# A change to a kernel

A Trainium2 kernel in Tile. Each change is traced through the code before it is run; then its result is given, and at the end why.

## The inputs

From the reference program:

~~~python
D_MODEL = 1024
BATCH = 1
SEQ = 2048
DEPTH = 1
CTX_LEN = 256
GRID_W = 64
N_MIXERS = 4
GROUP_W = D_MODEL // N_MIXERS
HEADS = 4
HEAD_V = GROUP_W // HEADS
HEAD_QK = HEAD_V // 2
N_DIR = 2
D_FF = 4 * D_MODEL
N_MOD = 6
CHUNK = 64
EPS = 1e-6
GN_EPS = 64e-5
M_INIT = -1e30
ML_SIZES = (HEADS * HEAD_QK, HEADS * HEAD_QK, GROUP_W, GROUP_W, N_DIR * HEADS, N_DIR * HEADS)
RW_DECAY_LORA = 64
RW_ICLR_LORA = 64
RW_GATE_LORA = 128
RW_DECAY_SCALE = math.exp(-0.5)
RW_SIZES = (GROUP_W, GROUP_W, GROUP_W, RW_DECAY_LORA, RW_ICLR_LORA, RW_GATE_LORA)
GLA_GATE_LORA = 16
GLA_LOGIT_NORM = 16.0
GL_SIZES = (HEADS * HEAD_QK, HEADS * HEAD_QK, GROUP_W, GLA_GATE_LORA, GROUP_W)
GD_CONV = 3
GD_SIZES = (3 * GROUP_W, GROUP_W, N_DIR * HEADS, N_DIR * HEADS)
ML_W = sum(ML_SIZES)
RW_W = sum(RW_SIZES)
GL_W = sum(GL_SIZES)
GD_W = sum(GD_SIZES)
P_IN = ML_W + RW_W + GL_W + GD_W
kernel_name = 'hybrid_mlstm_rwkv7_gla_gdn_prefix_block'
_first_inputs = setup_inputs
~~~

The reference program's inputs, by name, type and shape:

~~~text
x: float32 [1, 2048, 1024]
c: float32 [1, 1024]
ctx: float32 [1, 256, 1024]
c_ctx: float32 [1024]
ada_w: float32 [1, 1024, 6144]
ada_b: float32 [1, 6144]
norm1_w: float32 [1, 1024]
norm2_w: float32 [1, 1024]
w_in: float32 [1, 1024, 3632]
w_out: float32 [1, 1024, 1024]
ml_ig_b: float32 [1, 2, 4]
ml_fg_b: float32 [1, 2, 4]
ml_norm_w: float32 [1, 256]
rw_mu_prev: float32 [1, 1024]
rw_mu_next: float32 [1, 1024]
rw_w0: float32 [1, 2, 256]
rw_w_up: float32 [1, 2, 64, 256]
rw_a0: float32 [1, 2, 256]
rw_a_up: float32 [1, 2, 64, 256]
rw_g_up: float32 [1, 128, 256]
rw_k_k: float32 [1, 256]
rw_k_a: float32 [1, 256]
rw_r_k: float32 [1, 256]
rw_gn_w: float32 [1, 256]
rw_gn_b: float32 [1, 256]
gl_gate_up: float32 [1, 2, 16, 128]
gl_gate_b: float32 [1, 2, 128]
gl_norm_w: float32 [1, 256]
gd_conv_w: float32 [1, 3, 3, 768]
gd_a_log: float32 [1, 2, 4]
gd_dt_bias: float32 [1, 2, 4]
gd_norm_w: float32 [1, 256]
mlp_w1: float32 [1, 1024, 4096]
mlp_w2: float32 [1, 4096, 1024]
final_norm_w: float32 [1024]
~~~

## The kernel

This version passes the check below. Parts that the changes do not touch are left out, as marked.

~~~python
# ... lines 1 to 3 stand in the diff
import numpy as np
import concourse.bass as bass
import concourse.tile as tile
from concourse import mybir
F32 = mybir.dt.float32
F32R = mybir.dt.float32r
BF16 = mybir.dt.bfloat16
I32 = mybir.dt.int32
AF = mybir.ActivationFunctionType
ALU = mybir.AluOpType
AX = mybir.AxisListType
# ... lines 15 to 17 left out
L = 2304
NCTX = 256
NCH = 36
KT = 8
# ... lines 22 to 28 left out
KEEP = [None, "R", "R", "L", "L", None]
HAVE = [(), (), ("R",), (), ("L",), ("L", "R")]
PARTS = [(0, 1), (2,), (3,), (4,), (5,)]
TM = (6, 18, 20, 24, 26)
QT = (4, 5, 9, 11, 14, 16, 22)
# ... lines 34 to 37 left out
def host_constants():
# ... lines 39 to 43 left out
    for d in range(2):
        inc, st = incl[d].astype(np.float32), strict[d].astype(np.float32)
        c[f"rwmask{d}"] = np.tile(np.concatenate([inc, st, st, inc], 1), (2, 1))
        c[f"neg{d}"] = np.tile(np.where(incl[d], 0, -1e30).astype(np.float32), (2, 1))
        c[f"inc{d}"] = np.tile(inc.astype(np.int32), (2, 1))
# ... lines 49 to 59 left out
    c["first"] = fr
# ... lines 61 to 66 left out
def _fm(v):
    return np.ascontiguousarray(v.reshape(-1, 128).T)
def host_layout(I):
    f = {k: np.asarray(v) for k, v in I.items()}
    A = {}
    A["xT"] = np.concatenate([f["ctx"][0], f["x"][0]], 0).T.reshape(KT, 128, L)
# ... lines 73 to 75 left out
    A["ada"] = np.stack([aw.reshape(KT, 128, 48, 128).transpose(2, 1, 0, 3).reshape(48, 128, 1024)[b] if by_pe(b)
                         else aw.T.reshape(48, 128, 1024)[b] for b in range(48)])
# ... lines 78 to 80 left out
    ML, RW, GL, GD = 0, 784, 1808, 2592
    p32 = np.arange(128).reshape(2, 2, 32).transpose(1, 0, 2).reshape(-1)
    seq = np.r_[0:128]
    grp = [GD + 256 + seq, GD + 384 + seq, GD + 512 + seq, GD + 640 + seq, GD + seq, GD + 128 + seq,
# ... lines 85 to 89 left out
    pairs = [np.concatenate([grp[i].reshape(2, 64), grp[i + 1].reshape(2, 64)], 1).reshape(-1) for i in TM]
    A["wp"] = np.stack([w[:, g].reshape(2, 4, 128, 256).transpose(0, 2, 1, 3).reshape(2, 128, KT, 128) for g in pairs])
    A["wg"] = np.stack([w[:, g].reshape(KT, 128, 128).transpose(1, 0, 2) for i, g in enumerate(grp)
# ... lines 93 to 106 left out
    for r, (a, b) in enumerate(CHUNKS):
        for i, k in enumerate(("ml_ig_b", "ml_fg_b", "gd_a_log", "gd_dt_bias")):
# ... lines 109 to 114 left out
    A["ggb"] = np.ascontiguousarray(f["gl_gate_b"][0][:, p32].T)
# ... lines 116 to 120 left out
    A.update({"k_" + k: v for k, v in host_constants().items()})
# ... lines 122 to 124 left out
ORDER = mybir.DependencyInfo(mybir.DependencyClass.NoSync, mybir.DependencyReason.DATA)
SL = [slice(0, 64), slice(64, 128)]
C3 = "p (c t) -> p c t"
class Bank:
    def __init__(self, t):
        self.t, self.last = t, {}
class Kern:
    def __init__(self, ctx, tc, A, out):
        self.ctx, self.tc, self.nc, self.A, self.out = ctx, tc, tc.nc, A, out
        nc = self.nc
        self.V, self.S, self.G, self.T, self.DQ = nc.vector, nc.scalar, nc.gpsimd, nc.tensor, nc.sync
    def tt(self, o, a, b, op, e=None):
        return (e or self.V).tensor_tensor(out=o, in0=a, in1=b, op=op)
    def ts(self, o, a, s1, op0, s2=None, op1=None, e=None):
        if op1 is None:
            return (e or self.V).tensor_scalar(o, a, s1, None, op0)
        return (e or self.V).tensor_scalar(o, a, s1, s2, op0, op1)
    def stt(self, o, a, s, b, op0, op1):
        return self.V.scalar_tensor_tensor(o, a, s, b, op0, op1)
    def act(self, o, a, f, scale=1.0, bias=0.0, accum=None):
        if accum is not None:
            return self.S.activation(o, a, f, bias=bias, scale=scale, accum_out=accum)
        return self.S.activation(o, a, f, bias=bias, scale=scale)
    def dma(self, o, i, q=None):
        return (q or self.DQ).dma_start(out=o, in_=i)
    def dmas(self, o, i, ax=1):
        for k in range(o.shape[ax]):
            ix = (slice(None),) * ax + (k,)
            self.dma(o[ix], i[ix])
    def grp(self, t, par, mms):
        for k, (o, l, r) in enumerate(mms):
            i = self.T.matmul(o, l, r, start=k == 0, stop=k == len(mms) - 1)
            if k == 0:
                p = t.last.get(par)
# ... lines 159 to 164 stand in the diff
        return Bank(pool.tile([128, 512], F32, tag=tag, name=nm, bufs=bufs))
    def mm(self, o, l, r, start=True, stop=True):
        return self.T.matmul(o, l, r, start=start, stop=stop)
    def tr(self, o, i, n=128):
        b, m = i.base_partition(), i.shape[1]
        I = self.ident[b:b + n, b:b + n]
        if m < 128:
            return self.T.matmul(o, i, I, start=True, stop=True)
        return self.T.transpose(o, i, I)
    def inv_sqrt(self, o, m, t):
        self.tt(o, m, self.mhalf[:o.shape[0], :o.shape[1]], ALU.pow, e=self.G)
# ... lines 176 to 191 left out
    def consts(self):
# ... lines 193 to 206 left out
        self.first = v["k_first"]
# ... lines 208 to 214 left out
        self.dma(self.rgn.rearrange("p x f d -> p (x f d)"), A["rgn"].to_broadcast([128, 512]))
# ... lines 216 to 227 left out
    def scratch(self):
# ... lines 229 to 233 left out
        for r, (t0, n) in enumerate(ROUNDS):
# ... lines 235 to 239 left out
            mk(f"rows{r}", (2, nch, 2, 2, 5, 64))
# ... lines 241 to 252 left out
    def fill(self):
# ... lines 254 to 257 left out
        for ft in range(2):
            c = 256 + 129 * ft
            for par, p in enumerate(SL):
                self.dma(X["tm"][:, :, par, c:c + 1].rearrange("c t o -> t c o"), one[p, :NCH].unsqueeze(2))
        zb = z[:, :520].unsqueeze(1).to_broadcast([128, 4, 520])
# ... lines 263 to 266 left out
    def silu_small(self, p, o, x, nm):
# ... lines 268 to 272 left out
        self.V.reciprocal(n, e)
        self.tt(o, x, n, ALU.mult)
    def phase0(self):
# ... lines 276 to 279 left out
        with self.tc.tile_pool(name="p0", bufs=1) as p:
            cr = p.tile([16, 128], F32, name="crow")
            self.dma(cr, self.A["crow"])
            self.silu_small(p, self.sc.rearrange("p j k -> p (j k)"), self.vec["cfm"].rearrange("p j k -> p (j k)"), "a")
            self.silu_small(p, cr, cr, "b")
            self.dma(self.X["sc"], cr)
# ... lines 286 to 288 left out
    def cond(self, j, tag, bufs):
        t = (self.sp if tag[:2] == "s_" else self.pp).tile([128, 1024], F32, tag=tag, name="cond", bufs=bufs)
        self.dma(t, self.X["sc"].rearrange("(j k) d -> j (k d)", j=2)[j:j + 1].to_broadcast([128, 1024]))
        return t
    def mod_pe(self, bk, b, w=None):
        if w is None:
# ... lines 295 to 297 left out
        self.grp(bk, 0, [(bk.t[:, 2 * b:2 * b + 2], w[:, k], self.sc[:, :, k]) for k in range(KT)])
    def mod_ve(self, b, js, w=None, rest=None):
        if w is None:
            w = self.sp.tile([128, 1024], F32, tag="s_x", name="adaw", bufs=self.sb["s_x"])
        self.dma(w, self.A["ada"][b])
        for j, c in js:
            o = w if j == js[-1][0] else rest
            self.V.scalar_tensor_tensor(o, w, 1.0, c, ALU.mult, ALU.mult, accum_out=self.modv[:, b, j:j + 1])
    def mod_bias(self, lo, hi, nj):
        m = self.modv[:, lo:hi, 0:nj]
        self.tt(m, m, self.adab[:, lo:hi].unsqueeze(2).to_broadcast([128, hi - lo, nj]), ALU.add)
    def first_mods(self):
        c = self.cp
        bk = self.bank(self.pd, "pd", "ps_mod")
        js = [(j, self.cond(j, t, 1)) for j, t in enumerate(("s_b", "s_x"))]
        bufs = [self.wst.tile([128, 1024], F32, tag=t, name="adaw", bufs=self.wb) for t in ("wst", "whi", "wlo") for _ in range(2)]
        for t in ("hh", "hl"):
# ... lines 315 to 319 left out
        for k in range(KT):
            for b in (k, 8 + k):
                w = bufs.pop(0)
                if w is None:
# ... lines 324 to 331 left out
            self.V.tensor_copy(m[:, :, k - 1], bk.t[:, 0:32].rearrange("p (x k j) -> p x k j", x=2, j=2)[:, :, k - 1])
            m = m[:, :, k - 1:k + 1]
            ab = self.adab[:, 0:16].rearrange("p (x k) -> p x k", x=2)[:, :, k - 1:k + 1]
            self.tt(m, m, ab.unsqueeze(3).to_broadcast([128, 2, 2, 2]), ALU.add)
# ... lines 336 to 354 left out
    def psum(self, nm, tag="pp"):
        return self.ps.tile([128, 512], F32, tag=tag, name=nm, bufs=self.pb[tag])
    def inv_rms(self, src, n, o):
# ... lines 358 to 369 left out
        for i in range(nb):
            self.mm(bk[:bs, 2 * i:2 * i + 2], o[:, bs * i:bs * i + bs], self.ones)
# ... lines 372 to 375 left out
        self.act(rb, rs[:bs, :nb].unsqueeze(2).to_broadcast([bs, nb, 128]), AF.Copy)
        pr = self.psum("ps_rb", "pc")
        for i in range(nb):
            self.rms_last = self.tr(pr[:, bs * i:bs * i + bs], rb[:, i], bs).ins.name
        self.act(o, pr[:, :n], AF.Copy)
        yield
    def tokens(self, parts):
        o, l = 0, []
        for r in parts:
            l.append((r,) + ROUNDS[r] + (o,))
# ... lines 386 to 390 left out
    def round_rms(self, parts, keep=False):
        l, w = self.tokens(parts)
        self.rbr = self.pp.tile([128, 512], F32, tag="rbr", name="rbr", bufs=1)
        def src(k):
            if keep and k >= 6:
# ... lines 396 to 399 left out
            if not keep:
                return x, x
            self.kept.append(x)
# ... lines 403 to 407 left out
    def make_h(self, parts):
        l, w = self.tokens(parts)
        hh = self.hp.tile([128, KT, 512], F32R, tag="hh", name="hh")
        hl = self.hp.tile([128, KT, 512], F32R, tag="hl", name="hl")
        for k in range(KT):
# ... lines 413 to 422 left out
            self.act(hh[:, k, :w], x, AF.Copy)
            self.tt(hl[:, k, :w], x, hh[:, k, :w].bitcast(F32), ALU.subtract)
        self.hT = hh, hl
        self.cols = {r: slice(o, o + n) for r, _, n, o in l}
        self.cols[None] = slice(0, w)
    def load_w(self, src, m=128, lo=None):
        w = self.wst.tile([128, KT, m], F32, tag="wst", name="w_f", bufs=self.wb)
        self.dma(w, src)
        hi = self.wst.tile([128, KT, m], F32R, tag="whi", name="w_hi", bufs=self.wb)
        self.act(hi, w, AF.Copy)
        wl = self.wst.tile([128, KT, m], F32R, tag="wlo", name="w_lo", bufs=self.wb)
        self.tt(wl, w, hi.bitcast(F32), ALU.subtract, e=lo)
        return hi, wl
    def dense(self, o, pairs, start=True, stop=True):
        n = len(pairs)
        first = None
        for k, (ah, al, bh, bl) in enumerate(pairs):
            m = self.mm(o, ah, bh, start and k == 0, False)
            first = first or m
            self.mm(o, ah, bl, False, False)
            self.mm(o, al, bh, False, stop and k == n - 1)
        return first
    def fm_tile(self, i, r=None, m=128):
# ... lines 446 to 450 left out
        both = r == 1 and i not in QT
        c = self.cols[None if both else r]
        hh, hl = self.hT
# ... lines 454 to 458 left out
    def tm_pair(self, i, r=None):
# ... lines 460 to 468 left out
        for o in range(0, self.cols[None].stop, 256):
            b = self.bank(self.pd, "pd", "ps_z")
            for a in range(2):
                t = slice(o + 128 * a, o + 128 * a + 128)
                mms = []
                for k in range(KT):
                    hh, hl = (h[:, k, t] for h in self.hT)
# ... lines 476 to 499 left out
        for par in range(2):
            self.tm_put(st[:, :, par], dst[:, :, 1 - par], n)
    def to_tm(self, src, dst, f0):
        nch = src.shape[1] // 64
        ps = self.psum("ps_tm")
        st = self.t2("tm")
# ... lines 506 to 547 left out
    def gd_scalars(self, r):
# ... lines 549 to 560 left out
        rows = self.gp.tile([128, 3, 64], F32, tag="gs_rows", name="gs_rows", bufs=1)
# ... lines 562 to 581 left out
        tot, st = mk("tot", 4), mk("st", 4)
        for d in range(2):
            sl = SL[d]
# ... lines 585 to 603 left out
    def col_out(self, r, d, f0, srcs):
# ... lines 605 to 607 left out
        ps = self.psum("ps_col", "pc")[:, :3 * np_].rearrange("p (k r) -> p k r", k=3)
# ... lines 609 to 611 left out
        st = self.gp.tile([128, 8, 3, 2], F32, tag="gs_cols", name="gs_cols", bufs=2)[:, :nch]
        for par, p in enumerate(SL):
            h = 2 * nch * par
            self.act(st[p], ps[p, :, h:h + 2 * nch].rearrange("p k (f c) -> p c k f", f=2), AF.Copy)
        for par, p in enumerate(SL):
# ... lines 617 to 619 left out
    def gd_conv(self, r, wi, ti):
        ps = self.fm_tile(wi, r)
# ... lines 622 to 651 left out
                self.G.tensor_copy(img[:, 0:2, 1:65], self.gcar["L"][ti].rearrange(r2, b=64))
            if "R" in HAVE[r]:
                self.G.tensor_copy(img[:, n0 + nn:n0 + nn + 2, 1:65], self.gcar["R"][ti].rearrange(r2, b=64))
# ... lines 655 to 692 left out
    def tm_tiles(self, i, chunks, dst, f0, fill, r=None):
        banks = self.tm_pair(i, r)
        st = self.t4("tm").rearrange("p (i r w) -> p i r w", r=2, w=128)
# ... lines 696 to 721 left out
        for ft in range(2):
# ... lines 723 to 730 left out
        for ft in range(2):
# ... lines 732 to 740 left out
    def rw_mix(self, r, wi, ti, own=None):
        c0, mp, mn = self.rc0[:, ti:ti + 1], self.vec["mup"][:, ti:ti + 1], self.vec["mun"][:, ti:ti + 1]
        ps = self.fm_tile(wi, r)
# ... lines 744 to 748 left out
        p0 = 64 if s0 > a else 1
# ... lines 750 to 756 left out
            self.G.tensor_copy(zb[:, 0:65], self.rcar["L"][ti])
        if "R" in HAVE[r]:
            self.G.tensor_copy(zb[:, n0 + nn:n0 + nn + 65], self.rcar["R"][ti])
# ... lines 760 to 767 left out
    def rw_round(self, r, *between):
        hasq = r > 0
# ... lines 770 to 778 left out
        for ft in range(2):
# ... lines 780 to 797 left out
    def rw_group(self, r, ft, c0, c1, k, kk, wa, rr, v, gl):
        X = self.X
        hasq = r > 0
# ... lines 801 to 808 left out
        for d in range(2):
# ... lines 810 to 843 left out
            ke = self.t2("ke").rearrange("p (a c t) -> p a c t", a=2, t=64)[:, :, :nc_]
# ... lines 845 to 849 left out
            st = self.t2("st").rearrange("p (i r x w) -> p i r x w", r=2, x=2, w=64)
# ... lines 851 to 857 left out
        for i, b in enumerate(ws):
            t = slice(a0 + 64 * b, a0 + 64 * b + 128)
            self.tr(pv[:, 0, i], v[:, t])
            if hasq:
                self.mm(pv[:, 1, i], gl[:, t], self.rgup[:, fs])
# ... lines 863 to 865 left out
        if not hasq:
# ... lines 867 to 870 left out
        for i, b in enumerate(ws):
            self.mm(pb[:, 2 * i:2 * i + 2], kts[0][:, 64 * b:64 * b + 128], self.headsel)
        bo = self.small(4, "bon")
        self.V.tensor_copy(bo, pb[:, 0:4])
        bo = bo.rearrange("p (i r) -> p i r", r=2).unsqueeze(3).to_broadcast([128, 2, 2, 64])
        g = pv[:, 1]
        gw, gb = (self.rgn[:, x, ft:ft + 1].to_broadcast([128, 2, 128]) for x in range(2))
# ... lines 878 to 884 left out
    def ml_round(self, r):
        X = self.X
        t0, n = ROUNDS[r]
        cs = slice(t0 // 64, (t0 + n) // 64)
        nc_ = n // 64
        if r:
            q = self.t4("mq").rearrange("p (c x t) -> p c x t", x=2, t=64)[:, :nc_]
            ps = self.fm_tile(16, r)
            for x in range(2):
                self.act(q[:, :, x], ps.rearrange(C3, t=64), AF.Identity, scale=self.pairq[:, x:x + 1])
# ... lines 895 to 903 left out
    def ml_scalars(self, r):
# ... lines 905 to 916 left out
        for d in range(2):
            self.scan_add(b[SL[d]], fg[SL[d]], self.rm64, d == 1)
        self.tt(fg, fg, self.first, ALU.add)
        rv = lambda t, d: t[SL[d], ::-1] if d else t[SL[d]]
        for d in range(2):
            self.V.tensor_tensor_scan(rv(m, d), rv(fg, d), rv(ig, d), -1e30, ALU.add, ALU.max)
        self.tt(ig, b, ig, ALU.subtract)
        for k, t in enumerate((b, ig, m)):
            self.dma(X[f"msc{r}"][k], t)
        for d in range(2):
            e0 = 0 if d else 63
            for k, t in enumerate((b, m)):
                o = X[f"mce{r}"][d, k].rearrange("h c -> (h c)").unsqueeze(1)
                self.dma(o, t[64 * d:64 * d + np_, e0:e0 + 1])
    def ml_final(self, d, r):
# ... lines 932 to 938 left out
        if d in self.mcar:
            self.V.tensor_copy(me[:, 0:1], self.mcar[d])
# ... lines 941 to 943 left out
        self.V.tensor_tensor_scan(me[:, 1:nch + 1], rv(ce[:, 0]), rv(ce[:, 1]), me[:, 0:1], ALU.add, ALU.max)
        car = self.kp.tile([4, 1], F32, tag=f"mf_car{d}", name="mf_car", bufs=2)
        self.V.tensor_copy(car, me[:, nch:nch + 1])
        self.mcar[d] = car
        ot = self.gp.tile([4, 3, 8], F32, tag="mf_ot", name="mf_ot", bufs=2)[:, :, :nch]
        self.V.tensor_copy(rv(ot[:, 0]), me[:, 0:nch])
# ... lines 950 to 954 left out
        for x in range(4):
            self.dma(self.fs[d][32 * x:32 * x + 32, c0:c0 + nch], X["m_fs"][d, x:x + 1, c0:c0 + nch].to_broadcast([32, nch]))
        np_ = 4 * nch
        c2 = self.gp.tile([32, 2], F32, tag="mf_c2", name="mf_c2", bufs=2)[:np_]
        self.dma(c2.unsqueeze(2), X[f"mm0{r}"][d].rearrange("k h c -> (h c) k").unsqueeze(2))
        tl = lambda nm: self.gp.tile([32, 64], F32, tag=nm, name=nm, bufs=1)[:np_]
        bi, m, ee = (tl(x) for x in ("mf_bi", "mf_m", "mf_ee"))
        re = self.gp.tile([32, 2, 64], F32, tag="mf_re", name="mf_re", bufs=1)[:np_]
        b = tl("mf_b")
        for k, t in enumerate((b, bi, m)):
            self.dma(t, X[f"msc{r}"][k, 64 * d:64 * d + np_])
        self.stt(m, b, c2[:, 0:1], m, ALU.add, ALU.max)
        self.tt(re[:, 0], b, m, ALU.subtract)
        self.act(re[:, 1], re[:, 0], AF.Exp, bias=c2[:, 0:1])
# ... lines 969 to 971 left out
        self.row_out(r, d, 1, re[:, 0:1], 0)
        self.row_out(r, d, 4, re[:, 1:2], 0)
        self.finals.add((d, r))
        self.col_out(r, d, 326, [bi, ee, m])
    def gl_round(self, r):
        X = self.X
        t0, n = ROUNDS[r]
        cs = slice(t0 // 64, (t0 + n) // 64)
# ... lines 980 to 985 left out
        k = self.pair(r, n, "lk", "b2", self.b2)
# ... lines 987 to 990 left out
        for d in range(2):
            x, e = self.t2("lx")[:, :n], self.t2("le")[:, :n]
            ps = self.psum("ps_gg")
            self.mm(ps[:, :n], self.ggup[32:48, d], self.gz[32:48, self.cols[r]])
            self.act(x, ps[:, :n], AF.Identity, bias=self.vec["ggb"][:, d:d + 1])
# ... lines 996 to 1003 left out
            self.tt(c3(x), G3[:, :, end:end + 1].to_broadcast(bc), G3, ALU.subtract)
# ... lines 1005 to 1010 left out
            self.tt(c3(e), G3, G3[:, :, mid:mid + 1].to_broadcast(bc), ALU.subtract)
# ... lines 1012 to 1014 left out
            for h in range(0, nc_, 4):
                w = min(4, nc_ - h)
                y = self.t4("lq2").rearrange("p (c i x t) -> p c i x t", i=2, x=2, t=64)[:, :w]
                for i, u in enumerate((x, G)):
# ... lines 1019 to 1021 left out
                for i, o in enumerate((self.slot(d, 4), self.slot(d, 11))):
# ... lines 1023 to 1029 left out
    def common_pools(self):
        def pool(n, **kw):
            return self.ctx.enter_context(self.tc.tile_pool(name=n, **kw))
# ... lines 1033 to 1036 left out
    def phase_pools(self, es, n, lb, pb, *more):
        def pool(k, **kw):
            return es.enter_context(self.tc.tile_pool(name=n + k, reuse_waits="tile", **kw))
        self.lb, self.pb = lb, pb
        self.sb = {"s_b": 1, "s_x": 1, "x4": 2}
        self.ps = pool("ps", bufs=1, space=PSUM)
# ... lines 1043 to 1056 left out
    def round_(self, i, rw_done):
# ... lines 1058 to 1063 left out
        def first(r):
# ... lines 1065 to 1068 left out
        yield from self.together([first(r) for r in parts])
# ... lines 1070 to 1081 left out
    def solve(self, units, tags, fe):
        X, R = self.X, range
# ... lines 1084 to 1088 left out
        def find():
# ... lines 1090 to 1098 left out
            for j in R(31):
# ... lines 1100 to 1102 left out
                self.tt(o, bt[:, j, j + 1:32].unsqueeze(2).to_broadcast([np_, ni, nc_]),
                        xt[:, j, 0:nc_].unsqueeze(1).to_broadcast([np_, ni, nc_]), ALU.mult, e=fe)
# ... lines 1105 to 1108 left out
        prep = [lambda u=u, d=d, c0=c0: self.solve_prep(d, c0, sN[u], sv(0), sv(1)) for u, (d, c0) in enumerate(units)]
        post = [lambda u=u, d=d, c0=c0: self.solve_post(d, c0, sN[u], sD[u], sT[u], sv(0), sv(1))
                for u, (d, c0) in enumerate(units)]
        return prep, [find], post
    def solve_prep(self, d, c0, sN, A, B):
        X, R = self.X, range
# ... lines 1115 to 1121 left out
        for par in R(2):
            two = any(a <= c0 < b - 1 for a, b in CHUNKS)
            for c in ([slice(0, 2)] if two else [slice(0, 1), slice(1, 2)]):
                n = c.stop - c.start
                i = self.bg_of(c0 + c.start, d, par)[:, 0:n].rearrange("f c k t -> f (c k t)").unsqueeze(0)
                self.dma(gr[SL[par], :, c].rearrange("p f c k t -> p f (c k t)"), i.to_broadcast([64, 2, 128 * n]))
        gc = self.sp.tile([128, 12], F32, tag="gc", name="gc", bufs=2).rearrange("p (c k f) -> p c k f", c=2, k=3)
        for par in R(2):
            self.dma(gc[SL[par]].rearrange("p c k f -> p c (k f)"), X["tm"][c0:c0 + 2, :, 1 - par, self.td[d] + 320:self.td[d] + 326].rearrange("c t w -> t c w"))
        row = lambda k: gr[:, :, :, k].rearrange("p f c t -> p c f t")
        nt = B[:, 512:1024].rearrange("p (m c f t) -> p m c f t", m=2, c=2, f=2)
        ps = self.bank(self.qa, "yy", "ps_n", 1).t.rearrange("p (m c f t) -> p m c f t", m=2, c=2, f=2)
        for c in R(2):
            for f in R(2):
# ... lines 1136 to 1141 stand in the diff
        col = lambda k: gc[:, :, k].unsqueeze(3).to_broadcast(bc)
        a, b = (row(1), col(1)) if d == 0 else (col(1), row(1))
        self.tt(dd, a, b, ALU.subtract)
        self.ts(dd, dd, 0.0, ALU.min)
        self.act(dd, dd, AF.Exp)
        self.tt(dd, dd, row(0) if d == 0 else col(2), ALU.mult)
        self.tt(nt[:, 1], dd, ps[:, 1], ALU.mult)
        n3 = nt.rearrange("p m c f t -> p (m c f) t")
        for par in R(2):
            self.dma(sN[par, :, :4096].rearrange("c (j i) -> j c i", i=64), n3[SL[par]])
    def solve_post(self, d, c0, sN, sD, sT, A, B):
        X, R = self.X, range
        v = lambda t: t[:, :4096].rearrange("c (j i) -> j c i", i=64)
        T = A[:, 0:512].rearrange("p (c i) -> p c i", i=64)
        st, sx = (sT, sD) if d == 0 else (sD, sT)
        xb, nb = (A[:, x:x + 256].rearrange("p (c i) -> p c i", i=32) for x in (512, 768))
        z = B[:, :256].rearrange("p (c i) -> p c i", i=32)
        h = [slice(0, 32), slice(32, 64)]
        up = lambda par, x: slice(64 * (1 - par) + 32 * x, 64 * (1 - par) + 32 * x + 32)
        for par in R(2):
            self.dma(T[SL[1 - par]], v(st[par]))
            self.dma(xb[up(par, d)], v(sx[par])[h[d], :, h[d]])
# ... lines 1164 to 1179 stand in the diff
        self.solved.add((d, c0 // 2))
    def scan_pools(self):
        tc = self.tc
        def pool(n, **kw):
            return self.ctx.enter_context(tc.tile_pool(name=n, **kw))
        self.kp, self.wp = pool("kp", bufs=1), pool("wp", bufs=1)
        self.qa = pool("qa", bufs=1, space=PSUM)
        self.rwm, self.neg = ([self.vec[f"k_{k}{d}"] for d in range(2)] for k in ("rwmask", "neg"))
        t = self.kp.tile([128, 128], I32, name="inc")
        self.dma(t, self.A["k_inc"])
        self.inc = [t[:, 0:64], t[:, 64:128]]
# ... lines 1191 to 1193 left out
        for d in range(2):
            bufs = []
            for i in range(2):
                t = self.kp.tile([128, 2, 64], F32, name=f"glS{d}{i}")
                self.G.memset(t, 0.0)
                bufs.append(t)
            self.glS.append(bufs)
# ... lines 1201 to 1206 left out
    def lt(self, nm, shape, bufs=None):
        return self.lp.tile([128] + shape, F32, tag=nm, name=nm, bufs=bufs or self.lb.get(nm, self.lb.get("", 2)))
# ... lines 1209 to 1212 left out
    def group(self, d, c0):
        X, R, sl = self.X, range, SL
        assert (d, c0 // 2) in self.solved and all((d, r) in self.finals for r, (a, n) in enumerate(ROUNDS) if a <= 64 * c0 < a + n)
        s = self.ngr[d]
        self.ngr[d] += 1
        hasq = c0 >= 4
        other = sl[::-1]
        st = self.state[d]
        L = self.lt("L", [2, 10, 64])
        lo, w = (0, 6) if hasq else (1, 2)
        for par in R(2):
            o = self.slot(d, 7 + lo)
            self.dma(L[sl[par], par, lo:lo + w], X["fm"][sl[par], c0, o:o + w])
        for par in R(2):
            self.dma(st[other[par], par, 128:514], X["tm"][c0, :, 1 - par, 0:386])
        kc = self.lt("kc", [14, 64])
        ka, cfm = (kc[:, 7:14], kc[:, 0:7]) if d else (kc[:, 0:7], kc[:, 7:14])
        if hasq:
            o = 13 if d else 6
            self.dma(kc, X["fm"][:, c0, o:o + 14])
        else:
            o = self.slot(d, 0)
            self.dma(ka[:, :4], X["fm"][:, c0, o:o + 4])
# ... lines 1236 to 1238 left out
        i = X[f"rows{r}"][d, i].rearrange("h f k t -> h (f k t)").unsqueeze(1)
        self.dma(rw.rearrange("p f k t -> p (f k t)"), i.to_broadcast([2, 64, 640]))
        X64 = self.lt("t64", [2, 2, 64])
        i = X["t64"][d, c0 // 2].rearrange("p (m c w) -> p m c w", m=2, c=2)
        self.dma(X64.rearrange("p m f t -> p m (f t)"), i[:, :, c0 % 2])
# ... lines 1244 to 1248 left out
        if hasq:
            self.met.add(c0)
        f2, g2 = sl, [slice(128, 192), slice(192, 256)]
        s3 = "p (f d) -> p f d"
        gv, gk, mk = tms[:, 0:128], tms[:, 128:256], tms[:, 256:320]
        re, lk = tmd[:, 0:256].rearrange("p (f x d) -> p f x d", x=2, f=2), tmd[:, 256:320]
        gc, mc = (tmd[:, x:x + 6].rearrange("p (k f) -> p k f", k=3) for x in (320, 326))
        gr = lambda k: rw[:, :, k]
        cr = lambda ft: slice(128 + 64 * ft, 192 + 64 * ft)
        cl = lambda ft: slice(256 + 64 * ft, 320 + 64 * ft)
        cm = lambda ft: slice(384 + 65 * ft, 449 + 65 * ft)
        b = self.bank(self.qa, "att", "ps_att", 1).t
        rk = b[:, 0:256].rearrange("p (a t) -> p a t", t=64)
# ... lines 1262 to 1273 stand in the diff
        for par in R(2):
            q = other[par]
            self.tt(L[q, par, x], rk[q, x], m3[q, x], ALU.mult)
        if hasq:
            ara = self.wt("ara", [2, 64])
            self.tt(ara, ra, m3[:, 0:1].to_broadcast([128, 2, 64]), ALU.mult)
        bc = lambda t, k, w=64: t[:, k].unsqueeze(2).to_broadcast([128, 2, w])
        v3 = lambda t: t.rearrange(s3, f=2)
        ng = self.neg[d].unsqueeze(1).to_broadcast([128, 2, 64])
        if hasq:
# ... lines 1284 to 1287 left out
            for par in R(2):
                q = other[par]
                self.tt(L[q, par, 6:8], ga[q], pk[q], ALU.mult)
        kw = self.wt("kw", [2, 64])
        self.tt(kw, cfm[:, 0:2], gr(2), ALU.mult)
        if hasq:
            for par in R(2):
                p = sl[par]
                k2 = "p (k f) t -> p k f t"
                self.tt(L[p, par, 6:10].rearrange(k2, k=2), cfm[p, 2:6].rearrange(k2, k=2), rw[p, :, 3:5].rearrange("p f k t -> p k f t"),
                        ALU.mult)
        vb, ke, mke = self.wt("vb", [128]), self.wt("ke", [128]), self.wt("mke", [64])
        self.tt(v3(vb), v3(gv), bc(gc, 2), ALU.mult)
        self.tt(v3(ke), v3(gk), bc(gc, 0), ALU.mult)
        self.tt(v3(mke), v3(mk), bc(mc, 1, 32), ALU.mult)
        if hasq:
            md = self.wt("md", [2, 64])
            self.tt(md, gr(1), bc(mc, 0), ALU.subtract)
            self.tt(md, md, ng, ALU.add)
            self.act(md, md, AF.Exp)
            b = self.bank(self.qa, "att", "ps_ml", 1).t
            pm, ps = (b[:, x:x + 128].rearrange("p (f t) -> p f t", f=2) for x in (0, 128))
            for par in R(2):
                self.mm(pm[other[par]], cfm[sl[par], 6], cfm[sl[par], 4:6])
            for par in R(2):
# ... lines 1313 to 1368 stand in the diff
            p = sl[par]
            for x, eg in ((0, rw[p, :, 3, e:e + 1]), (128, self.reg[p, d, :, c0:c0 + 1])):
                y = slice(x, x + 128)
                self.tt(v3(new[p, par, y]), v3(st[p, par, y]), eg.to_broadcast([64, 2, 64]), ALU.mult, e=self.G)
        for par in R(2):
            p = sl[par]
            o = new[p, par, 0:256]
            self.tt(o, o, b.t[p, 0:256], ALU.add)
            for x, y, w, f in ((384, 256, 65, self.fs[d]), (256, 321, 64, self.leg[:, d])):
                tw = lambda t: t.unsqueeze(1).to_broadcast([64, 2, w])
                self.stt(new[p, par, x:x + 2 * w].rearrange(s3, f=2), tw(st[p, par, x:x + w]), f[p, c0:c0 + 1], tw(b.t[p, y:y + w]),
                         ALU.mult, ALU.add)
        if not hasq:
            return
        yall = self.lt("yall", [GC, 4, 128])
        if second:
            gat = self.lt("gat", [GC, 1152])
            self.by_half(gat[:, 0], X["gat"][c0])
# ... lines 1387 to 1404 stand in the diff
                self.act(dn, b.t[:, 0:130:129], AF.Abs)
                self.tt(dn, dn, mc[:, 2], ALU.max)
                self.V.reciprocal(dn, dn)
                self.tt(y, v3(b.t[:, 1:129]), dn.unsqueeze(2).to_broadcast([128, 2, 64]), ALU.mult)
                if second:
                    self.tt(y, y, v3(yp[:, 0, 0]), ALU.add, e=self.G)
            else:
                y = yall[:, 0, 1:4].rearrange("p m f -> p (m f)")
                if second:
                    self.tt(y, b.t[:, 0:384], yp[:, 0, 1:4].rearrange("p m f -> p (m f)"), ALU.add)
# ... lines 1415 to 1428 left out
    def finish(self, yall, gat):
# ... lines 1430 to 1437 left out
        self.V.reduce_sum(s1, yr, axis=AX.X)
        self.stt(yr, s1.unsqueeze(3).to_broadcast([128, GC, 2, 64]), -1.0 / 64, yr, ALU.mult, ALU.add)
        self.act(sq, y, AF.Square)
        self.V.reduce_sum(ss, sq, axis=AX.X)
# ... lines 1442 to 1444 left out
        self.tt(y, y, rs.unsqueeze(2).to_broadcast(bc), ALU.mult)
# ... lines 1446 to 1454 left out
    def tails(self, blocks):
        A, X, R = self.A, self.X, range
        TB, FG = 512, 4
# ... lines 1458 to 1461 left out
        def up(f0, h, fin=iter(())):
            aa = []
            for f in R(f0, f0 + FG):
                w = self.load_w(A["w1"][f], 128, self.G if f % 2 else None)
                p = ps5("ps_f")
                self.dense(p, [(w[0][:, k], w[1][:, k], h[0][:, k], h[1][:, k]) for k in R(KT)])
                ah = self.pp.tile([128, TB], F32R, tag="ah", name="ah", bufs=FG + 1)
                al = self.pp.tile([128, TB], F32R, tag="al", name="al", bufs=FG + 1)
                r = self.t2("relu")
                self.act(r, p, AF.Relu)
                self.tt(r, r, r, ALU.mult)
                self.act(ah, r, AF.Copy)
                self.tt(al, r, ah.bitcast(F32), ALU.subtract)
                aa.append((ah, al))
                for _ in R(2):
                    next(fin, None)
                yield
            return aa
        def down(f0, aa, x1, qs=R(4), rms=None):
            for q in qs:
                w = self.load_w(A["w2"][f0 // FG, q], 128, self.G if q % 2 else None)
                ps = [ps5("ps_a") for _ in R(2)]
                for x, i in ((0, R(3)), (1, R(2)), (0, R(3, 4)), (1, R(2, 4))):
                    m = self.dense(ps[x], [(w[0][:, 2 * k + x], w[1][:, 2 * k + x]) + aa[k] for k in i], i[0] == 0, i[-1] == FG - 1)
                    if rms and q == 3 and x == 1 and i[0] == 0:
                        self.tc.add_manual_dep(m.ins, rms, ORDER, reason="the next block's norm first")
                for x, p in enumerate(ps):
# ... lines 1489 to 1491 left out
        def final(tok, x1):
# ... lines 1493 to 1495 left out
            for x in R(4):
                for k in R(2 * x, 2 * x + 2):
                    self.stt(x1[:, k], x1[:, k], self.vec["fnw"][:, k:k + 1], rbr, ALU.mult, ALU.mult)
                for t, n, o in tok:
                    k = slice(2 * x, 2 * x + 2)
                    self.dma(out[:, k, t - NCTX:t - NCTX + n], x1[:, k, o:o + n])
        prev = None
        fin = iter(())
        for parts in blocks:
            cs = [c for a, n in parts for c in R(a, a + n)]
            tok = [(64 * a, 64 * n, 64 * sum(m for _, m in parts[:i])) for i, (a, n) in enumerate(parts)]
            assert all(c in self.done for c in cs)
# ... lines 1508 to 1510 left out
            if prev:
                yield from down(32 - FG, *prev[1:], R(1))
            hh = self.hp.tile([128, KT, TB], F32R, tag="hh", name="h2h")
            hl = self.hp.tile([128, KT, TB], F32R, tag="hl", name="h2l")
            for m in R(4):
                y = self.pp.tile([128, 8, 128], F32, tag="mix", name="mixT", bufs=2)
                for t, n, o in tok:
                    k = slice(o // 64, (o + n) // 64)
# ... lines 1519 to 1521 left out
                if m == 3:
                    self.act(o(hh), v, AF.Copy)
                    self.tt(o(hl), v, o(hh).bitcast(F32), ALU.subtract, e=self.G)
                    continue
                for x in R(2):
                    nw = self.vec["nw"][:, m, x:x + 1]
                    self.act(o(hh)[:, x], v[:, x], AF.Copy, scale=nw)
                    self.stt(o(hl)[:, x], v[:, x], nw, o(hh)[:, x].bitcast(F32), ALU.mult, ALU.subtract)
            yield
            if prev:
                yield from down(32 - FG, *prev[1:], R(1, 1))
            for c in R(KT):
                w = self.load_w(A["wout"][c], 128, self.G if c % 2 else None)
                p = ps5("ps_o")
                self.dense(p, [(w[0][:, k], w[1][:, k], hh[:, k], hl[:, k]) for k in R(KT)])
# ... lines 1537 to 1541 left out
            for k in R(KT):
# ... lines 1543 to 1545 left out
                self.act(hh[:, k], h, AF.Identity, bias=b)
                self.stt(hl[:, k], h, b, hh[:, k].bitcast(F32), ALU.add, ALU.subtract)
            if prev:
                yield from down(32 - FG, *prev[1:], R(1, 4), self.rms_last)
                fin = final(prev[0], prev[2])
            for f0 in R(0, 32, FG):
                aa = yield from up(f0, (hh, hl), fin)
                if f0 + FG < 32:
                    yield from down(f0, aa, x1)
            prev = tok, aa, x1
        yield from down(32 - FG, *prev[1:])
        yield from final(prev[0], prev[2])
def interleave(gen, queue, steps, n, lo=0.0, hi=1.0, extra=()):
    done, i = 0, -1
    for i, _ in enumerate(gen):
# ... lines 1561 to 1566 left out
        f = (i + 1 - lo * n) / ((hi - lo) * n)
# ... lines 1568 to 1573 left out
def body(ctx, tc, A, out):
# ... lines 1575 to 1592 left out
    def solves(*us, beside=False):
        ss = [K.solve(u, ("x4", "x4") if beside and i % 2 else ("s_b", "s_x"), K.V if beside else K.G) for i, u in enumerate(us)]
        wait = [None] * 5
        for i, (prep, find, post) in enumerate(ss):
# ... lines 1597 to 1603 left out
    with ExitStack() as both:
        K.sp = both.enter_context(tc.tile_pool(name="sp", bufs=1))
# ... lines 1606 to 1644 left out
def kernel(**inputs):
    import concourse.bacc as _bacc
    from concourse.bass_utils import run_bass_kernel_spmd as _run
# ... lines 1648 to 1655 left out
    return np.ascontiguousarray(r.results[0]["out"].reshape(1024, 2048).T).reshape(1, 2048, 1024)
~~~

## The check

Each version is built for the chip and then run in the instruction-level simulator with its race detector on. The run must end, and the outputs must be finite and agree with the reference within bounds. A version can fail by a data race, a semaphore race, a deadlock, NaN or inf, wrong values, a read of memory that it has not written, or a refusal by the build. The simulator fills memory that was never written with NaN and refuses most reads of bytes that still belong to an earlier tile. Tile gives a tile its slot at its first write; tiles of one tag take their slots in the order in which the code first writes them, while other ready work may be reordered; a deadlock over slots is found when the kernel is built. The race detector takes semaphore waits and drains, with what follows from them, as order. Queue order serves between TensorE's matmuls and transposes, except in the row-tile case below; on another engine it does not order a compute instruction's write after an earlier compute instruction's read, whatever the distance. It also counts as data races, when nothing orders them, two engines on one PSUM bank and 32-partition quadrant, reads included; two matmuls from different row tiles of one tiling mode into one bank and quadrant; and two Pool instructions in which different Q7 cores both read or both write the same 16 partitions, the cores being counted from each operand's start partition. A wait on an engine's compute instruction covers its earlier compute instructions. Most reads of SBUF or PSUM bytes last written under another tensor's name are refused, padding included.

## Change 1, to the kernel above

~~~diff
--- before.py
+++ after.py
@@ -1,3 +1,4 @@
+import collections
 import math
 from contextlib import ExitStack
 from itertools import chain
@@ -159,6 +160,15 @@
                 if p is not None:
                     self.tc.add_manual_dep(i.ins, p, ORDER, reason="one sum at a time in a bank")
         t.last[par] = i.ins.name
+    def weave(self, t, mms):
+        left = collections.Counter(m[0] for m in mms)
+        for half, o, l, r in mms:
+            left[half] -= 1
+            p = t.last.get(half)
+            i = self.T.matmul(o, l, r, start=p is None, stop=not left[half], skip_group_check=True)
+            if p is not None:
+                self.tc.add_manual_dep(i.ins, p, ORDER, reason="the first product of the bank's rows first")
+            t.last[half] = i.ins.name
     def bank(self, pool, tag, nm, bufs=None):
         if bufs is None:
             return Bank(pool.tile([128, 512], F32, tag=tag, name=nm))
@@ -1136,6 +1146,7 @@
                 for p in SL:
                     lr = (ab[p, c, x] for x in ((f, 2 + f) if d == 0 else (2 + f, f)))
                     self.mm(ps[p, 0, c, f], *lr)
+                for p in SL:
                     self.mm(ps[p, 1, c, f], gk[p, c, f], gk[p, c, f])
         self.act(nt[:, 0], ps[:, 0], AF.Copy, scale=-1.0)
         bc = [128, 2, 2, 64]
@@ -1164,16 +1175,19 @@
             self.dma(nb[up(par, 0)], v(sN[par])[h[0], :, h[1]])
         ps = self.bank(self.qa, "yy", "ps_s", 1).t.rearrange("p (x c i) -> p x c i", x=2, i=32)
         p1, p2 = ps[:, 0], ps[:, 1]
-        for par in R(2):
-            lo, hi = up(par, 0), up(par, 1)
-            for c in R(8):
+        lh = [(up(par, 0), up(par, 1)) for par in R(2)]
+        for c in R(8):
+            for lo, hi in lh:
                 self.mm(p1[hi, c], nb[lo, c], xb[lo, c] if d == 0 else T[lo, c, h[0]])
+        for lo, hi in lh:
             self.act(z[hi], p1[hi], AF.Copy)
-            for c in R(8):
+        for c in R(8):
+            for lo, hi in lh:
                 if d == 0:
                     self.mm(p2[lo, c], z[hi, c], T[hi, c, h[1]])
                 else:
                     self.mm(p2[hi, c], xb[hi, c], z[hi, c])
+        for lo, hi in lh:
             o = lo if d == 0 else hi
             self.act(T[o, :, h[1 - d]], p2[o], AF.Copy, scale=-1.0)
         self.dma(X["t64"][d, c0 // 2], T.rearrange("p c i -> p (c i)"))
@@ -1262,12 +1276,14 @@
         ra, pk = (b[:, x:x + 128].rearrange("p (f t) -> p f t", f=2) for x in (256, 384))
         lo, w = (0, 2) if hasq else (1, 1)
         for ft in R(2):
-            for par in R(2):
-                p, q = sl[par], other[par]
-                x, n = (2 * ft, 2) if hasq else (1 + ft, 1)
-                self.mm(rk[q, x:x + n], ka[p, 3 * ft], L[p, par, x:x + n])
-                if hasq:
-                    self.mm(ra[q, ft], ka[p, 1 + ft], L[p, par, 3 * ft])
+            x, n = (2 * ft, 2) if hasq else (1 + ft, 1)
+            both = [(p, q, L[p, par]) for par, (p, q) in enumerate(zip(sl, other))]
+            for p, q, l in both:
+                self.mm(rk[q, x:x + n], ka[p, 3 * ft], l[:, x:x + n])
+            if hasq:
+                for p, q, l in both:
+                    self.mm(ra[q, ft], ka[p, 1 + ft], l[:, 3 * ft])
+                for p, q, l in both:
                     self.mm(pk[q, ft], cfm[p, ft], cfm[p, 2 + ft])
         m3 = self.rwm[d].rearrange("p (a t) -> p a t", t=64)
         x = slice(0, 4) if hasq else slice(1, 3)
@@ -1313,56 +1329,41 @@
                 q = other[par]
                 self.tt(L[q, par, 8:10], md[q], pm[q], ALU.mult)
             lS = self.glS[d][s % 2]
-            h = [slice(0, 32), slice(32, 64)]
             for par in R(2):
-                for jh in R(2):
-                    p0 = 64 * (1 - par) + 32 * jh
-                    full = jh == d
-                    i0 = 0 if full else 32 * jh
-                    i1 = 64 if full else 32 * jh + 32
-                    self.mm(ps[p0:p0 + 32, :, i0:i1], ka[sl[par], 6, 32 * jh:32 * jh + 32], ka[sl[par], 4:6, i0:i1])
-            def keep(p, hh):
-                m = self.inc[d][p, hh].unsqueeze(1).to_broadcast([p.stop - p.start, 2, 32])
-                self.V.copy_predicated(lS[p, :, hh], m, ps[p, :, hh])
-            keep(slice(0, 128), h[1 - d])
-            for par in R(2):
-                keep(slice(64 * par + 32 * d, 64 * par + 32 * d + 32), h[d])
+                self.mm(ps[other[par]], ka[sl[par], 6], ka[sl[par], 4:6])
+            m = self.inc[d].unsqueeze(1).to_broadcast([128, 2, 64])
+            self.V.copy_predicated(lS, m, ps)
             for par in R(2):
                 q = other[par]
                 self.G.tensor_copy(L[q, par, 4:6], lS[q])
         def chb(nm):
             return self.bank(self.qa, "ch", nm, 1)
         b = chb("ps_R")
-        for ft in R(2):
-            for par in R(2):
-                p, q = sl[par], other[par]
-                self.grp(b, 1 - par, [(b.t[q, f2[ft]], L[:, par, 1 + ft], st[:, par, cr(ft)])])
-                self.grp(b, 1 - par, [(b.t[q, g2[ft]], kw[p, ft], st[p, par, f2[ft]])])
+        fp = [(ft, par, sl[par], other[par]) for ft in R(2) for par in R(2)]
+        self.weave(b, [(1 - par, b.t[q, f2[ft]], L[:, par, 1 + ft], st[:, par, cr(ft)]) for ft, par, p, q in fp]
+                   + [(1 - par, b.t[q, g2[ft]], kw[p, ft], st[p, par, f2[ft]]) for ft, par, p, q in fp])
         rR, gR = self.wt("rR", [128]), self.wt("gR", [128])
         self.act(rR, b.t[:, 0:128], AF.Copy)
         self.tt(gR, vb, b.t[:, 128:256], ALU.add)
         b = chb("ps_U")
-        for ft in R(2):
-            for par in R(2):
-                p, q = sl[par], other[par]
-                self.mm(b.t[q, f2[ft]], X64[q, 0, ft], rR[q, f2[ft]])
-                self.mm(b.t[q, g2[ft]], X64[q, 1, ft], gR[q, f2[ft]])
+        for m, o, r in ((0, f2, rR), (1, g2, gR)):
+            for ft, par, p, q in fp:
+                self.mm(b.t[q, o[ft]], X64[q, m, ft], r[q, f2[ft]])
         U = self.wt("U", [128])
         self.act(U, b.t[:, 0:128], AF.Copy)
         for par in R(2):
             q = other[par]
             self.V.tensor_copy(st[q, par, 0:128], b.t[q, 128:256])
         b = chb("ps_S")
-        for par in R(2):
-            p, t = sl[par], other[par]
-            for ft in R(2):
-                q = slice(64 * par + 32 * ft, 64 * par + 32 * ft + 32)
-                self.grp(b, par, [(b.t[q, 256:321], mke[t, 32 * ft:32 * ft + 32], st[t, par, cm(ft)])])
-                self.grp(b, par, [(b.t[q, 321:385], lk[t, 32 * ft:32 * ft + 32], st[t, par, cl(ft)])])
-            for ft in R(2):
-                o = b.t[p, cr(ft)]
-                self.grp(b, par, [(o, re[t, ft, ft], st[t, par, cr(ft)]), (o, re[t, ft, 1 - ft], U[t, f2[ft]])])
-                self.grp(b, par, [(b.t[p, f2[ft]], ke[t, f2[ft]], st[t, par, f2[ft]])])
+        q = lambda par, ft: slice(64 * par + 32 * ft, 64 * par + 32 * ft + 32)
+        fh = lambda ft: slice(32 * ft, 32 * ft + 32)
+        mms = []
+        for x, w, k, c in ((256, 65, mke, cm), (321, 64, lk, cl)):
+            mms += [(par, b.t[q(par, ft), x:x + w], k[t, fh(ft)], st[t, par, c(ft)]) for ft, par, p, t in fp]
+        mms += [(par, b.t[p, f2[ft]], ke[t, f2[ft]], st[t, par, f2[ft]]) for ft, par, p, t in fp]
+        mms += [(par, b.t[p, cr(ft)], re[t, ft, ft], st[t, par, cr(ft)]) for ft, par, p, t in fp]
+        mms += [(par, b.t[p, cr(ft)], re[t, ft, 1 - ft], U[t, f2[ft]]) for ft, par, p, t in fp]
+        self.weave(b, mms)
         new = self.state[d] = self.state_tile()
         e = 0 if d else 63
         for par in R(2):
@@ -1387,18 +1388,16 @@
             yp, gat = gat[:, :, 0:512].rearrange("p c (m f) -> p c m f", m=4), gat[:, :, 512:]
         for ms in ("m", "lgr"):
             b = self.bank(self.qa, "yy", "ps_y" + ms, 1)
+            first, then = [], []
             for mi, mm in enumerate(ms):
                 w = 65 if mm == "m" else 64
                 y4 = b.t[:, 128 * mi:128 * mi + 2 * w].rearrange("p (f w) -> p f w", f=2)
-                for ft in R(2):
-                    for par in R(2):
-                        p, q = sl[par], other[par]
-                        o = y4[q, ft]
-                        x, c = {"m": (8 + ft, cm(ft)), "l": (4 + ft, cl(ft)), "g": (6 + ft, f2[ft]), "r": (3 * ft, cr(ft))}[mm]
-                        l = [(o, L[:, par, x], st[:, par, c])]
-                        if mm == "r":
-                            l.append((o, ara[q, ft], U[q, f2[ft]]))
-                        self.grp(b, 1 - par, l)
+                for ft, par, p, q in fp:
+                    x, c = {"m": (8 + ft, cm(ft)), "l": (4 + ft, cl(ft)), "g": (6 + ft, f2[ft]), "r": (3 * ft, cr(ft))}[mm]
+                    first.append((1 - par, y4[q, ft], L[:, par, x], st[:, par, c]))
+                    if mm == "r":
+                        then.append((1 - par, y4[q, ft], ara[q, ft], U[q, f2[ft]]))
+            self.weave(b, first + then)
             if ms == "m":
                 y = v3(yall[:, 0, 0])
                 dn = self.wt("dn", [2])
~~~

### Trace

**Step 1. The hunks in order.**
- Imports: `collections`, used by `weave`.
- `weave`: new issuer of many sums into one bank. `start` is true only when `t.last` holds nothing for that half; `stop` falls on the half's last product.
- `solve_prep`: the two matmuls per (c, f) become two loops over `SL`, bank "yy".
- `solve_post`: the two halves alternate inside the c loops; p1, z, p2 and T are touched.
- `group`, "att" bank: rk, ra and pk are issued by kind, halves alternating.
- `group`, GLA scores: four 32-row matmuls become two 64-row ones, and one `copy_predicated` covers [128, 2, 64].
- `group`, "ch" banks: `ps_R` and `ps_S` go to `weave`; `ps_U` is reordered.
- `ps_ym` and `ps_ylgr` go to `weave`.

**Step 2. `solve_prep`.** Does any quadrant see two row tiles? `ps[p, 0, c, f]` and `ps[p, 1, c, f]` take operands on partitions p and write partitions p. Rows 0-63 reach quadrants 0 and 1 only, rows 64-127 quadrants 2 and 3 only. Every product is a single matmul with start true, so a cleared bit harms no sum. Closed.

**Step 3. `solve_post`.** `lh` is [(64:96, 96:128), (0:32, 32:64)]. For c = 0, 3 and 7 alike, `p1[hi, c]` goes from row tile 64 to quadrant 96 and from row tile 0 to quadrant 32. With d = 0, `p2[lo, c]` goes from 96 to 64 and from 32 to 0, so each quadrant has one row tile. With d = 1, `p2[hi, c]` comes from row tile 96 into quadrant 96, where row tile 64 wrote p1. Can those meet? The moving operand is `z[hi, c]`, written by `self.act(z[hi], p1[hi], AF.Copy)`, which reads all of that p1 quadrant. All p1 products of it are therefore complete before p2 begins there. The second half's ACT read is of quadrant 32 while p2 writes quadrant 96, so those are disjoint. T is read at `h[0]` of lo or `h[1]` of hi, and is written in the other half of the rows. Closed.

**Step 4. The "att" bank.** `both` gives (0:64, 64:128, L[0:64, 0]) and (64:128, 0:64, L[64:128, 1]). `l[:, x:x + n]` equals the old `L[p, par, x:x + n]`, and `l[:, 3 * ft]` the old ra operand. With hasq false, x is 1 then 2 and n is 1, as before. Rows p always reach q. Closed.

**Step 5. GLA scores.** Shapes: out [64, 2, 64], stationary [64, 64], moving [64, 2, 64]. The added block (d = 0: j 32-63, i 0-31) is strictly non-causal. `self.inc[d]` is zero there, so `copy_predicated` leaves the zero that `self.G.memset(t, 0.0)` put into lS. The mask view is [128, 64] broadcast to [128, 2, 64], matching `lS` and `ps`. Could the extra block overflow? The gates are referenced to the chunk's mid in the shown `G3 - mid` line, and the logits are divided by 16 per the name `GLA_LOGIT_NORM`; nothing printed pushes it to infinity. The local `h` goes; its uses in the printed rest of `group` go with it, and lines 1415 to 1428 are left out. No finding here.

**Step 6. `weave` in `ps_R`.** `b` is a fresh `Bank`, so `last` is empty. The first two products are half 1 with `b.t[64:128, 0:64]` and half 0 with `b.t[0:64, 0:64]`, both M = 64 and start true. Each clears the bank's bits in both quadrants of its half. The remaining products have start false and columns 64:128, 128:192 and 192:256, all clear, so they overwrite. Within a quadrant the K = 128 products come first, then K = 64 products from one row tile. The manual chain fixes the order per half. Correct.

**Step 7. `ps_U`.** Products now run m = 0 (columns 0:64, 64:128) and then m = 1 (columns 128:192, 192:256), through `self.mm` with start true each time. X64[q] has M = 64, so every product clears the bank over both quadrants of q and then sets its own columns. After the last product of each half, the set bits are columns 192:256 on all four quadrants; all other columns are clear. U and st copies read the values. Correct in itself.

**Step 8. `ps_S`.** The tag is "ch" with `bufs` 1, so this is the same physical bank as `ps_U`. Bits persist, since only TensorE instructions change them. Does the first product of each half clear both quadrants? `fp` order is (ft, par) = (0,0), (0,1), (1,0), (1,1). The first list entry is x = 256, w = 65:
- (0,0): `q(0, 0)` = 0:32, half 0, `p is None`, start true. M = 32.
- (0,1): `q(1, 0)` = 64:96, half 1, start true. M = 32.
- (1,0): `q(0, 1)` = 32:64, half 0, `last` set, start false.
- (1,1): `q(1, 1)` = 96:128, start false.

The Trainium skill's PSUM page states that a `first_mm` matmul clears the whole 2 KiB bank but only on the 32-partition quadrants it writes. Quadrants 1 (32-63) and 3 (96-127) are therefore never cleared in this bank use. The removed code set start at the head of every `grp`, the M = 64 ones included.

**Step 9. Following the stale bits.** In quadrants 1 and 3, columns 256:321, 321:385, 0:64, 64:128 and 128:192 are clear after step 7, so first writes overwrite correctly. Columns 192:256 are set. `cr(1)` is 192:256. The product `b.t[p, cr(1)]` from `re[t, 1, 1]` and `st[t, par, cr(1)]` has start false: on partitions 0-31 it overwrites, on 32-63 it adds to what `ps_U` left, which is the `X64[q, 1, 1]` times `gR` result. The third product then adds properly. Half 1 does the same on 96-127.

**Step 10. Where it goes.** `self.tt(o, o, b.t[p, 0:256], ALU.add)` with `o = new[p, par, 0:256]` takes columns 192:256, so rows 32-63 of the RWKV state for ft = 1 gain the delta-rule vectors, every chunk, in both directions. These feed `ps_R` and the y of "r" in later chunks. The stale numbers are finite, as `ps_U` wrote them. Nothing later resets the state.

**Step 11. `ps_y`.** First products have M = 64 and both quadrants of each half are cleared. "r" is started in `first` and completed by `then`, with nothing in between clearing bits. `ara[q]`, `U[q]` go from rows q to q. Closed.

**Step 12. Weighing.** The fault of steps 8 to 10 holds on every schedule, from the first group whose `ps_S` follows `ps_U`. No unordered access was found. The accumulate does touch bytes of an earlier tile, so a refusal of that implicit read is a lesser possibility; the Trainium skill describes only a silent wrong sum. The forecast is finite wrong values.

Verdict before the run: it gives wrong values (chance of passing: 6 in 100).

### Result

The version read memory that it had not written, or went out of bounds.

~~~text
RuntimeError: Attempt to read data for psum tensor ps_S_4655 (id: 151) accessed memory that's potentially conflicting with
  - ps_U_4642 (line 175, 
~~~

## Trying a fix

Step 8 found it: `ps_S` opens with 32-row products, so quadrants 32-63 and 96-127 are never cleared. The accumulate of step 9 on columns 192:256 is the implicit read that the message refuses: `ps_S_4655` over bytes of `ps_U_4642`. Line 175, in `bank`, allocates the latter. The message is cut after that.

~~~diff
--- before.py
+++ after.py
@@ -1358,9 +1358,8 @@
         q = lambda par, ft: slice(64 * par + 32 * ft, 64 * par + 32 * ft + 32)
         fh = lambda ft: slice(32 * ft, 32 * ft + 32)
-        mms = []
+        mms = [(par, b.t[p, cr(ft)], re[t, ft, ft], st[t, par, cr(ft)]) for ft, par, p, t in fp]
         for x, w, k, c in ((256, 65, mke, cm), (321, 64, lk, cl)):
             mms += [(par, b.t[q(par, ft), x:x + w], k[t, fh(ft)], st[t, par, c(ft)]) for ft, par, p, t in fp]
         mms += [(par, b.t[p, f2[ft]], ke[t, f2[ft]], st[t, par, f2[ft]]) for ft, par, p, t in fp]
-        mms += [(par, b.t[p, cr(ft)], re[t, ft, ft], st[t, par, cr(ft)]) for ft, par, p, t in fp]
         mms += [(par, b.t[p, cr(ft)], re[t, ft, 1 - ft], U[t, f2[ft]]) for ft, par, p, t in fp]
         self.weave(b, mms)
~~~

Each half now opens `ps_S` with a 64-row `re` product, which clears both its quadrants; the chain holds it first. The 32-row products then find clear bits and overwrite, and the `U` product adds to its own partial sum. `ps_R` and `ps_y` already open with 64 rows. The same 16 products remain and no tile is added. Left over: a fault in the reordered banks that this refusal hid, which the recount does not show. Chance of passing: 88 in 100.

The patched version produced NaN or inf.

~~~text
NonfiniteError: ps_ml_6567 has 89 nonfinite elements, 0.543212890625%
~~~

### A second try, on top of the first

The first fault is gone: no refused read remains, and one that it hid shows. The message counts 89 nonfinite elements of `ps_ml_6567`; 89 / 0.00543212890625 is 16384 = 128 * 2 * 64, the view that `self.V.copy_predicated(lS, m, ps)` now reads. Step 5 let the added block through. For d = 0 it is j 32-63 against i 0-31, where the shown `G3 - mid` gating likely makes both factors grow away from mid, so their product can overflow. The mask discards the block, but the read meets it. The change's `self.mm(ps[other[par]], ka[sl[par], 6], ka[sl[par], 4:6])` set it off. A repair must neither form nor read that block: a 64-row product for columns `h[1 - d]`, a 32-row one for `h[d]`, halves alternating, and the old `keep` reads.

~~~diff
--- before.py
+++ after.py
@@ -1330,8 +1330,16 @@
                 self.tt(L[q, par, 8:10], md[q], pm[q], ALU.mult)
             lS = self.glS[d][s % 2]
+            h = [slice(0, 32), slice(32, 64)]
             for par in R(2):
-                self.mm(ps[other[par]], ka[sl[par], 6], ka[sl[par], 4:6])
-            m = self.inc[d].unsqueeze(1).to_broadcast([128, 2, 64])
-            self.V.copy_predicated(lS, m, ps)
+                self.mm(ps[other[par], :, h[1 - d]], ka[sl[par], 6], ka[sl[par], 4:6, h[1 - d]])
+            for par in R(2):
+                p0 = 64 * (1 - par) + 32 * d
+                self.mm(ps[p0:p0 + 32, :, h[d]], ka[sl[par], 6, h[d]], ka[sl[par], 4:6, h[d]])
+            def keep(p, hh):
+                m = self.inc[d][p, hh].unsqueeze(1).to_broadcast([p.stop - p.start, 2, 32])
+                self.V.copy_predicated(lS[p, :, hh], m, ps[p, :, hh])
+            keep(slice(0, 128), h[1 - d])
+            for par in R(2):
+                keep(slice(64 * par + 32 * d, 64 * par + 32 * d + 32), h[d])
             for par in R(2):
                 q = other[par]
~~~

The four products form exactly the blocks of the version that passed, and three `keep` copies read only those. Each is a single product with start true, so the bits cleared by the second product harm no sum, and each half keeps one row tile. The unwritten 32 by 32 block is never read. No tile is added. What remains is a later fault in the reordered banks that this one hid, which seems small. Chance of passing: 90 in 100.

The patched version passed the check.

The pass bears out both cures together. The first hunk, run alone, ended the refusal and exposed the second fault; the second hunk was not tested without the first, nor was the patched version run on a chip. The overflow rests on left-out gating lines. The first forecast's "same 16 products" is false: `ps_S` has 20. "Must neither form nor read" asks for more than was shown, since forming alone was not tried. Given up: the two full-width GLA products, which are four products again, and the single full-width GLA read. `weave` could still assert a wide first product.

## Why change 1 failed

`weave` decides `start` per half, with `start=p is None` and `p = t.last.get(half)`, but the bits it must clear belong to quadrants. The PSUM page of the Trainium skill gives the rule: `first_mm` clears the bank only on the quadrants written. By it a chip would silently add the stale sums: harm. In the kernel before, `grp` protected these lines with `start=k == 0`, starting every sum itself.

The second fault has another rule: a predicate chooses which elements are written and does not keep the rest of the source from being read, and the check asks that what is read be finite. The 32-row products and the narrow `keep` copies protected this: the far non-causal block was neither computed nor read. The zeros of `self.inc[d]` protect only `lS`, so this part of the change made the check fail without a wrong value in `lS` being shown.

The trace in hindsight. Steps 8 and 9 found the first cause and the columns; step 12 named the wrong first failure. It set aside the refusal because "the Trainium skill describes only a silent wrong sum". That is the chip's behaviour, while the failure class depends on the checker, whose printed description says that the simulator refuses most reads of bytes that still belong to an earlier tile. Its handling of PSUM follows the written bits, so step 9's "adds to what `ps_U` left" was already the refused access, and it comes before any output can be compared.

Step 10 follows only rows 32-63 into the state. Rows 96-127 gain the same kind of stale term, as step 9's last sentence implies.

Step 5 closed the overflow question on "nothing printed pushes it to infinity", an absence, and relied on the mask. The second run found nonfinite elements in that bank, and the patched version, which leaves the block out, passed. The removed lines were the hint: they took care to skip exactly that block, in the products and in the reads.

To carry over. When one start flag is made to serve several sums in a PSUM bank, check that a starting matmul covers every 32-partition quadrant that later non-starting ones write; where a missed quadrant still has bits set by an earlier tile in the columns that they write, forecast the simulator's refusal before wrong values. When a change computes a block that was skipped before, bound its values even if a mask discards them.
